# A change to a kernel

A Trainium2 kernel in Tile. Each change is traced through the code before it is run; then its result is given, and at the end why.

## The inputs

From the reference program:

~~~python
D_MODEL = 1024
BATCH = 1
SEQ = 512
DEPTH = 1
CHUNK = 64
N_MEM = 256
EPS = 1e-6
NEG_INF = -1e30
N_NORMS = 6
BRANCH_DIM = D_MODEL // 2
N_BRANCH = 3
HEAD_DIM = 64
A_Q_HEADS = BRANCH_DIM // HEAD_DIM
A_KV_HEADS = 2
A_GROUP = A_Q_HEADS // A_KV_HEADS
A_Q_DIM = A_Q_HEADS * HEAD_DIM
A_KV_DIM = A_KV_HEADS * HEAD_DIM
WINDOW = 128
WINDOW_CHUNKS = WINDOW // CHUNK
ATT_BLOCK = 128
SGU_CHUNK = 128
SGU_GROUPS = 4
SGU_DIM = BRANCH_DIM
SGU_GROUP_DIM = SGU_DIM // SGU_GROUPS
POOL_WINDOWS = (2, 4, 8, 16)
POOL_GROUPS = 4
POOL_DIM = BRANCH_DIM
POOL_GROUP_DIM = POOL_DIM // POOL_GROUPS
IN_SIZES = (A_Q_DIM, A_KV_DIM, A_KV_DIM, SGU_DIM, SGU_DIM, POOL_DIM, N_BRANCH * D_MODEL)
IN_DIM = A_Q_DIM + 2 * A_KV_DIM + 2 * SGU_DIM + POOL_DIM + N_BRANCH * D_MODEL
MEM_HEADS = 4
MEM_HEAD_DIM = 128
MEM_DIM = MEM_HEADS * MEM_HEAD_DIM
D_FF = 4 * D_MODEL
kernel_name = "hybrid_gated_parallel_streaming_trunk"
_drawn_inputs = setup_inputs
def setup_inputs(seed: int = 0) -> dict:
    key = jax.random.key(seed)
    ks = jax.random.split(key, 20)
    f32 = jnp.float32
    def dense(k, shape, fan_in):
        return jax.random.normal(k, shape, f32) * (fan_in ** -0.5)
    return {
        "x": jax.random.normal(ks[0], (BATCH, SEQ, D_MODEL), f32),
        "mem": jax.random.normal(ks[1], (BATCH, N_MEM, D_MODEL), f32),
        "g_norm": 1.0 + 0.1 * jax.random.normal(ks[2], (DEPTH, N_NORMS, D_MODEL), f32),
        "g_mem": 1.0 + 0.1 * jax.random.normal(ks[3], (DEPTH, D_MODEL), f32),
        "w_in": dense(ks[4], (DEPTH, D_MODEL, IN_DIM), D_MODEL),
        "attn_sinks": 0.5 * jax.random.normal(ks[5], (DEPTH, A_Q_HEADS), f32),
        "w_spatial": dense(ks[6], (DEPTH, SGU_GROUPS, SGU_CHUNK, SGU_CHUNK), SGU_CHUNK),
        "b_spatial": 1.0 + 0.1 * jax.random.normal(ks[7], (DEPTH, SGU_GROUPS, SGU_CHUNK), f32),
        "g_sgu": 1.0 + 0.1 * jax.random.normal(ks[8], (DEPTH, SGU_DIM), f32),
        "w_pool": dense(ks[9], (DEPTH, POOL_GROUPS, POOL_GROUP_DIM, POOL_GROUP_DIM), POOL_GROUP_DIM),
        "pool_scale": 1.0 + 0.1 * jax.random.normal(ks[10], (DEPTH, POOL_DIM), f32),
        "w_branch": dense(ks[11], (DEPTH, N_BRANCH, BRANCH_DIM, D_MODEL), BRANCH_DIM),
        "w_out": dense(ks[12], (DEPTH, D_MODEL, D_MODEL), D_MODEL),
        "w_q_mem": dense(ks[13], (DEPTH, D_MODEL, MEM_DIM), D_MODEL),
        "w_kv_mem": dense(ks[14], (DEPTH, D_MODEL, 2 * MEM_DIM), D_MODEL),
        "w_o_mem": dense(ks[15], (DEPTH, MEM_DIM, D_MODEL), MEM_DIM),
        "w_up": dense(ks[16], (DEPTH, D_MODEL, D_FF), D_MODEL),
        "w_down": dense(ks[17], (DEPTH, D_FF, D_MODEL), D_FF),
    }
def setup_inputs(seed=0):
    import zlib
    import numpy as np
    out = dict(_drawn_inputs(seed))
    spreads = {}
    factors = {'attn_sinks': 23.983}
    for name, (base, spread) in spreads.items():
        noise = np.random.default_rng([zlib.crc32(name.encode()), seed]).standard_normal(out[name].shape)
        drawn = base * np.exp(spread * noise) if base else spread * noise
        out[name] = __import__('jax').numpy.asarray(drawn.astype(out[name].dtype))
    for name, factor in factors.items():
        out[name] = (out[name] * factor).astype(out[name].dtype)
    return out
~~~

## The kernel

This version passes the check below. Parts that the changes do not touch are left out, as marked.

~~~python
import math
from contextlib import ExitStack
import numpy as np
import concourse.bass as bass
import concourse.tile as tile
from concourse import mybir
from concourse._compat import with_exitstack
F32 = mybir.dt.float32
F32R = mybir.dt.float32r
AF = mybir.ActivationFunctionType
ALU = mybir.AluOpType
AX = mybir.AxisListType
P = 128
D = 1024
S = 512
NT = S // P
KD = D // P
HALF = 256
M = 256
EPS = 1e-6
NEG = -8e30
NSLOT, NHALF, NBIG = 29, 9, 8
# ... lines 23 to 27 left out
UPK, UP0 = 4, 6
NPAIR = 4
# ... lines 30 to 35 left out
T_GATE = T_PC + 4
T_BR = T_GATE + 24
T_OUT = T_BR + 12
T_QM = T_OUT + 8
T_KM = T_QM + 4
T_VM = T_KM + 4
T_OM = T_VM + 4
T_UP = T_OM + 4
T_DN = T_UP + 32
START = (T_K, T_V, T_Q)
N_W = T_DN + 32
C_ID, C_MA, C_M0, C_RC = 0, 128, 384, 640
C_N = 656
# ... lines 49 to 55 stand in the diff
    sl = ctx.enter_context(tc.tile_pool(name="sl", bufs=1))
    pp = ctx.enter_context(tc.tile_pool(name="pp", bufs=8, space=bass.MemoryType.PSUM))
    cs = per.tile([P, C_N], F32, name="cs")
    vc = per.tile([P, V_N], F32, name="vc")
    ident = cs[:, C_ID:C_ID + P]
    ones = per.tile([P, 1], F32, name="ones")
    mhalf = per.tile([P, 4], F32, name="mhalf")
    nc.vector.memset(ones, 1.0)
    nc.vector.memset(mhalf, -0.5)
    def slot(name, dt=F32, shape=None):
        return sl.tile(shape or [P, S], dt, name=name, tag="slot", bufs=NSLOT)
# ... lines 67 to 74 stand in the diff
        return tuple(pool.tile([P, S], F32R, name=name + z, tag="act", bufs=2 * KD) for z in "hl")
    def bank(name="ps"):
        return pp.tile([P, 512], F32, name=name, tag="ps")
    keep = tc.keep_in_program_order
    def mm(*args, **kw):
        keep(nc.tensor.matmul(*args, **kw))
    def turn(o, i):
        keep(nc.tensor.transpose(o, i, ident))
    wdma = {}
    nparts = [0]
    def parts_of(name, shape=None):
        nparts[0] += 1
        pool, n = (late[0], NMORE) if late and nparts[0] % 4 == 0 else (wp, NRING)
        return tuple(pool.tile(shape or [P, 1024], F32R, name=f"w{c}{name}", tag=f"w{c}", bufs=n) for c in ("hi", "lo"))
    def wraw(i):
        return wp.tile([P, 1024], F32, name=f"wraw{i}", tag="wraw", bufs=2)
    def wtiles(i):
        return wraw(i), *parts_of(i)
    def wtile(i, fence=()):
        raw, hi, lo = wtiles(i)
        wdma[i] = nc.sync.dma_start(raw, wst[i]).ins
        with ExitStack() as c:
            for ins in fence:
                c.enter_context(tc.issue_after(ins))
            split(hi, lo, raw)
        return hi, lo
    def after(i, dst, src):
        with tc.issue_after(wdma[i]):
            nc.sync.dma_start(dst, src)
    def free(ins):
        return ins
    def split(hi, lo, src, order=free):
        return (order(nc.scalar.copy(hi, src)).ins,
                order(nc.vector.tensor_tensor(lo, src, hi.bitcast(F32), op=ALU.subtract)).ins)
    def split_scaled(hi, lo, src, g, order=free):
        order(nc.scalar.activation(hi, src, AF.Identity, scale=g))
        order(nc.vector.scalar_tensor_tensor(lo, src, g, hi.bitcast(F32), op0=ALU.mult, op1=ALU.subtract))
    def mm3(o, a, b, first, last):
        mm(o, lhsT=a[0], rhs=b[0], start=first, stop=False)
        mm(o, lhsT=a[0], rhs=b[1], start=False, stop=False)
        mm(o, lhsT=a[1], rhs=b[0], start=False, stop=last)
    def blk(w, j, n=P):
        return tuple(z[:, j * n:(j + 1) * n] for z in w)
    def cut(act, lo, hi):
        return tuple(z[:, lo:hi] for z in act)
    def halfcut(hf):
        return hf * HALF, (hf + 1) * HALF
    def gemm(w, act, j0, nk, ps, lo=0, hi=S):
        for k in range(nk):
            mm3(ps, blk(w, j0 + k), cut(act[k], lo, hi), k == 0, k == nk - 1)
    def sqacc(sacc, src, first, n, eng=None, order=free):
        if first:
            order(nc.scalar.activation(sacc, src, AF.Square))
        else:
            sq = half("sq") if n == HALF else slot("sq")
            order(nc.scalar.activation(sq, src, AF.Square))
            order((eng or nc.vector).tensor_tensor(sacc, sacc, sq, op=ALU.add))
    class Rstd:
        def __init__(self, sacc, n, dim=D):
            self.t = n // P
            ps = bank()
            for i in range(self.t):
                mm(ps[:, i:i + 1], lhsT=sacc[:, i * P:(i + 1) * P], rhs=ones, start=True, stop=True)
            ms, self.rs = tiny("ms"), sl.tile([P, 4], F32, name="rs", tag="rs", bufs=4)
            nc.vector.tensor_scalar(ms[:, :self.t], ps[:, :self.t], 1.0 / dim, EPS, op0=ALU.mult, op1=ALU.add)
            nc.gpsimd.tensor_tensor(self.rs[:, :self.t], ms[:, :self.t], mhalf[:, :self.t], op=ALU.pow)
        def spread(self):
            ps = bank()
            for i in range(self.t):
                mm(ps[:, i * P:(i + 1) * P], lhsT=self.rs[:, i:i + 1].broadcast_to([P, P]), rhs=ident,
                   start=True, stop=True)
            return ps[:, :self.t * P]
        def copied(self):
            n = self.t * P
            t = half("rb") if n == HALF else slot("rb")
            self.end = nc.vector.tensor_copy(t, self.spread()).ins
            return t
    with ExitStack() as c1:
        a = c1.enter_context(tc.tile_pool(name="a", bufs=1))
        def whole(name, dt=F32, shape=None):
            return a.tile(shape or [P, 4, HALF], dt, name=name, tag="s", bufs=8)
        rows2 = [a.tile([P, 2, S], F32, name=f"xr{i}", tag="wq", bufs=4) for i in range(4)]
        prob = {0: whole("s0")}
        warm, ps = slot("warm"), bank()
        nc.vector.memset(warm, 0.0)
        nc.scalar.activation(warm[:, P:2 * P], warm[:, :P], AF.Identity)
        for _ in range(WARM):
            mm(ps[:, :P], lhsT=warm[:, :P], rhs=warm[:, :P], start=True, stop=True)
        x0 = [slot(f"x0_{k}") for k in range(KD)]
        xg = [pair(f"xg{k}") for k in range(KD)]
# ... lines 165 to 190 left out
        def block(i, w=None, fence=()):
            ps = bank()
            gemm(w or wtile(i, fence), xg, 0, KD, ps)
            return ps
# ... lines 195 to 227 left out
        def products(n):
            ks = max(n - 1, 0) * P
# ... lines 230 to 238 left out
        def scores(i):
# ... lines 240 to 244 left out
            mx, ng, es, den, rd = (tiny(z) for z in ("mx", "ng", "es", "den", "rd"))
# ... lines 246 to 257 left out
        def normalised(i):
            es, den, rd = stats[i]
# ... lines 260 to 264 left out
        def turned(i):
            n, h = units[i]
            ptr[i] = tuple(whole(f"t{i}{z}", F32R, [P, 2, S]) for z in "hl")
            for kb in range(2 if n else 1):
                pt = bank()
# ... lines 270 to 272 left out
        def mixed(i):
            n, h = units[i]
            r = slice(h * 64, (h + 1) * 64)
            ks = max(n - 1, 0)
            po = bank()
# ... lines 278 to 319 left out
        for i in range(len(units) + LAG):
# ... lines 321 to 332 left out
            if i == 0:
                pt = bank()
# ... lines 335 to 358 left out
        nc.gpsimd.tensor_tensor(rsv, msv, mhalf, op=ALU.pow)
        def sub(o, p, q):
            nc.vector.tensor_tensor(o, p, q, op=ALU.subtract)
        def add(o, p, q):
            nc.vector.tensor_tensor(o, p, q, op=ALU.add)
        def mul(o, p, q):
            nc.vector.tensor_tensor(o, p, q, op=ALU.mult)
# ... lines 366 to 370 left out
        xs = {i: tuple(whole(f"x{i}{z}", F32R) for z in "hl") for i in (5, 7, 6, 3)}
        def quarters(j):
            lo, hi = rows2[j], rows2[2 + j]
# ... lines 374 to 398 left out
        wq, sg, acc, pss = {}, {}, {}, {}
        def quarter(n, ab, of="wq"):
# ... lines 401 to 411 left out
        def gready(n, i):
            if i == 1:
                src = wq[0]
            if i == 5:
                for pp in range(2):
                    add(wq[0][pp], wq[0][pp], wq[1][pp])
                src = wq[0]
            if i == 2:
                src = wq[2] = quarter(n, 2, "raw")
            if i == 6:
                src = wq[0]
            if i == 7:
                src = wq[1]
            if i == 4:
                for pp in range(2):
                    add(wq[0][pp], wq[0][pp], wq[2][pp])
                src = wq[0]
            if i == 3:
                src = quarter(n, 3, "raw")
            ws = []
# ... lines 432 to 473 left out
        def bunit(n, cc, t, ws):
# ... lines 475 to 477 left out
            if n == 0:
                acc[t, cc] = slot(f"acc{t}{cc}")
                nc.scalar.copy(acc[t, cc], ps)
            else:
                z = sg[t, cc]
                mul(z, z, ps)
                add(acc[t, cc], acc[t, cc], z)
        def bready(n, cc):
            return [wtile(T_BR + 4 * n + 2 * cc + p) for p in range(2)]
        def spatial():
            yb = quad("ybh"), quad("ybl")
            ys[1] = each(yb)
            for g in range(4):
                ps = bank()
                for n in range(NT):
                    mm(ps[:, n * P:(n + 1) * P], lhsT=vn[n][:, g * P:(g + 1) * P], rhs=wsT[:, g, :], start=True, stop=True)
                t = slot(f"sp{g}")
                nc.vector.tensor_tensor(t.rearrange("p (n i) -> p n i", n=NT), ps.rearrange("p (n i) -> p n i", n=NT),
                                        bsp[:, g:g + 1, :].broadcast_to([P, NT, P]), op=ALU.add)
                mul(t, t, u[:, g, :])
                split(*ys[1][g], t)
        def pooled():
            ps = [bank() for _ in range(4)]
            for g in range(4):
                mm(ps[g], lhsT=wpool[:, g, :], rhs=c[:, g, :], start=True, stop=True)
            yc = quad("ych"), quad("ycl")
            ys[2] = each(yc)
            for g in range(4):
                split_scaled(*ys[2][g], ps[g], vc[:, V_PS + g:V_PS + g + 1])
        mg = []
        def merged(hf):
            if not mg:
                mg.extend(pair(f"mg{k}") for k in range(KD))
            for k in range(0, KD, 2):
                pt = bank()
                for kk2 in range(2):
                    for tb in range(2):
# ... lines 515 to 521 stand in the diff
        got = {}
        def prepare(st):
            if st == ("B", 0, 1):
                quarters(0)
                for t in range(NT):
                    nc.vector.scalar_tensor_tensor(vn[t], vn[t], rsv[:, t:t + 1], gsg, op0=ALU.mult, op1=ALU.mult)
            if st == ("S",):
                quarters(1)
                gathered(0)
            if st[0] == "B":
                return bready(*st[1:])
            if st[0] == "G":
                return gready(*st[1:])
            if st[0] == "E":
                return bready(2, st[1])
        for n in range(-2, len(steps)):
            if n + 2 < len(steps):
                got[n + 2] = prepare(steps[n + 2])
            if n < 0:
                continue
            st = steps[n]
            if st[0] == "B":
                for t in range(NT):
                    bunit(*st[1:], t, got[n])
            if st[0] == "S":
                spatial()
            if st[0] == "P":
                pooled()
            if st[0] == "G":
                gproduct(*st[1:], got[n])
        e = got[len(steps) - 2], got[len(steps) - 1]
        for t in range(NT):
            for cc in range(2):
                bunit(2, cc, t, e[cc])
# ... lines 556 to 612 stand in the diff
        mt = {}
        def fetched(k):
            mt[k] = half(f"mt{k}")
            nc.gpsimd.dma_start(mt[k], memT[k * P:(k + 1) * P, :])
        def memory(k):
            if k + 4 < KD:
                fetched(k + 4)
            split_scaled(*mx[k], mt[k], vc[:, V_GM + k:V_GM + k + 1])
# ... lines 621 to 761 stand in the diff
        rel = {}
        def relu2(ps, i, lo, hi):
            g, a, j = i // 8, i % 8 // 4, i % 4
            if (g, a) not in rel:
                rel[g, a] = f.tile([P, NPAIR, S], F32, name=f"r{g}{a}", tag="r", bufs=2)
            z = rel[g, a][:, j, lo:hi]
            nc.scalar.activation(z, ps[:, :hi - lo], AF.Relu)
            nc.scalar.activation(z, z, AF.Square)
        def whole(name):
            return f.tile([P, 1024], F32, name=name, tag="q", bufs=8)
        qs = {}
        def loads(g, *quarters):
            for ab in quarters:
                for pp in range(2):
                    i = T_DN + 8 * g + 4 * ab[0] + 2 * ab[1] + pp
                    qs[g, ab, pp] = whole(f"q{ab[0]}{ab[1]}")
# ... lines 778 to 796 stand in the diff
            relu2(ps, j, 0, HALF)
        loads(0, (0, 0), (0, 1))
# ... lines 799 to 822 stand in the diff
            relu2(ps, i, 0, S)
        acc, sums = {}, {}
        def sub(o, p, q):
            nc.vector.tensor_tensor(o, p, q, op=ALU.subtract)
        def add(o, p, q):
            nc.vector.tensor_tensor(o, p, q, op=ALU.add)
        def halves(g, a):
            return rel[g, a][:, :, :HALF], rel[g, a][:, :, HALF:]
        def parts(src, name):
            act = parts_of(f"a{name}", [P, NPAIR, HALF])
            split(*act, src)
            return act
        def ready(g, i):
            def q(ab, pp):
                return qs[g, ab, pp]
            def new(name):
                sums[g, name] = f.tile([P, NPAIR, HALF], F32, name=name, tag="s", bufs=2)
                return sums[g, name]
            def plus(ab, of):
                for pp in range(2):
                    nc.gpsimd.dma_start(q(ab, pp), wst[T_DN + 8 * g + 4 * of[0] + 2 * of[1] + pp],
                                        accum_op=ALU.add)
            a0, a1 = halves(g, 0)
            if i == 1:
                first, second = a0, (0, 0)
            if i == 7:
                first, second = new("s3"), (0, 1)
                sub(first, a0, a1)
            if i > 1 and i != 7:
                b0, b1 = halves(g, 1)
            if i == 5:
                first, second = new("s1"), (0, 0)
                sub(first, b1, a1)
            if i == 6:
                first, second = new("s2"), (0, 0)
                add(first, sums[g, "s1"], a0)
            if i == 4:
                first, second = b1, (0, 0)
            if i == 3:
                first, second = sums[g, "s2"], (1, 1)
                sub(first, first, b0)
            if i == 2:
                first, second = b0, (1, 0)
            act, ws = parts(first, i), []
# ... lines 867 to 872 left out
            return act, ws
        def product(g, i, act, ws):
            for tb in range(2):
                ps = bank()
                for j in range(NPAIR):
                    mm3(ps, tuple(z[:, j, tb * P:(tb + 1) * P] for z in act), cut(ws[j // 2], j % 2 * 512, j % 2 * 512 + 512),
                        j == 0, j == NPAIR - 1)
                if g == 0:
                    acc[i, tb] = (slot(f"m{i}{tb}") if i not in (1, 7) else
                                  f.tile([P, S], F32, name=f"m{i}{tb}", tag="m", bufs=4))
                    nc.scalar.copy(acc[i, tb], ps)
                else:
                    add(acc[i, tb], acc[i, tb], ps)
        RESULT = {(0, 0): 2, (0, 1): 3, (1, 0): 4, (1, 1): 7}
        def combine():
            for tb in range(2):
                p = {n: acc[n, tb] for n in range(1, 8)}
                add(p[2], p[2], p[1])
# ... lines 891 to 896 left out
        xt, gy = {}, []
        def down(a, act, ws):
            for t in range(NT):
                hf, tb = divmod(t, 2)
                got, ms = [], None
                for lo, hi in ((0, 512), (512, 768), (768, 1024)) if a and t == NT - 1 else ((0, 512), (512, 1024)):
                    n, c = hi - lo, lo // 512
                    ps = bank()[:, :n]
                    for j in range(4):
                        x2 = cut(act[j], t * P, (t + 1) * P) if a else tuple(z[:, j, tb * P:(tb + 1) * P] for z in act[hf])
                        mm3(ps, x2, cut(ws[j], lo, hi), j == 0, j == 3)
                    yv = acc[RESULT[hf, c], tb][:, lo - 512 * c:hi - 512 * c]
# ... lines 909 to 915 stand in the diff
                            nc.vector.tensor_scalar_add(m2, s2, EPS)
                        else:
                            add(m2, s2, ms)
                        got.append((lo, hi, yv, yg))
                        ms = m2
# ... lines 921 to 932 stand in the diff
                steps += [("U", u - 4), ("U", u - 3), ("M", g, 1), ("U", u - 2), ("U", u - 1), ("M", g, 7)]
            steps += [("U", u), ("M", g, 5), ("U", u + 1), ("M", g, 6), ("U", u + 2), ("M", g, 4), ("U", u + 3),
                      ("M", g, 3), ("M", g, 2)]
        steps += [("C",)] + [("U", i) for i in range(28, 32)] + [("D", 0), ("D", 1)]
        def prepare(st):
            if st[0] == "U":
                return wtile(T_UP + st[1])
            if st[0] == "D":
                a = st[1]
                if a == 0:
                    gy.extend(slot(f"gy{c}") for c in range(2))
                    for c in range(2):
                        nc.sync.dma_start(gy[c], rows[0:1, 1032 + c * 512:1032 + (c + 1) * 512].broadcast_to([P, 512]))
                if a == 0:
                    act = [tuple(f.tile([P, NPAIR, HALF], F32R, name=f"e{c}", tag="q", bufs=8) for c in "hl")
                           for _ in range(2)]
                    for z, src in zip(act, halves(3, a)):
                        split(*z, src)
                else:
                    act = [pair(f"e{j}") for j in range(4)]
                    for j in range(4):
                        split(*act[j], rel[3, a][:, j, :])
                ws = [wtile(T_DN + 24 + 4 * a + j) for j in range(4)]
                if a == 0:
                    for t in range(NT):
                        xt[t] = whole(f"xt{t}")
                        nc.sync.dma_start(xt[t], xd[t * P:(t + 1) * P, :])
                return act, ws
            if st[0] == "M":
                g, i = st[1:]
                if st[1:] == (0, 1):
                    loads(0, (1, 1), (1, 0))
                got = ready(g, i)
                if i == 4 and g < 2:
                    loads(g + 1, (0, 0), (0, 1))
                if i == 2 and g < 2:
                    loads(g + 1, (1, 1), (1, 0))
                return got
        got = {}
        for n in range(-2, len(steps)):
            if n >= 0 and steps[n] == ("D", 0):
                got[n + 1] = prepare(steps[n + 1])
            if n + 2 < len(steps) and n + 2 != len(steps) - 1:
                got[n + 2] = prepare(steps[n + 2])
# ... lines 977 to 985 stand in the diff
            elif st[0] == "C":
                combine()
            else:
                down(st[1], *got.pop(n))
def _stationary(w, cols):
    k = w.shape[0] // P
    return [np.ascontiguousarray(w[:, c].reshape(k, P, P).transpose(1, 0, 2)).reshape(P, k * P) for c in cols]
def _stream(w_in, w_branch, w_out, w_q_mem, w_kv_mem, w_o_mem, w_up, w_down):
    r = np.arange
    blocks = lambda o, n: [r(o + i * P, o + (i + 1) * P) for i in range(n)]
# ... lines 996 to 1002 stand in the diff
    t += _stationary(w_in, blocks(768, 4))
    t += _stationary(w_in, blocks(1792, 4))
    for n in range(3):
        w = w_in[:, 2304 + n * D:2304 + (n + 1) * D]
        t += [two(w, 4 * a + 2 * p, c) for a in range(2) for c in range(2) for p in range(2)]
    for n in range(3):
        wb = w_branch[n]
# ... lines 1010 to 1020 stand in the diff
    return np.stack(t)
def _constants():
    c = np.zeros((P, C_N), np.float32)
    c[:, C_ID:C_ID + P] = np.eye(P)
    q = np.arange(P)[:, None] // 64
    k = np.arange(256)[None, :] // 64
    c[:, C_MA:C_MA + 256] = np.where((k <= q + 2) & (k >= q), 0.0, NEG)
    c[:, C_M0:C_M0 + 256] = np.where(k <= q, 0.0, NEG)
    c[:, C_RC:C_RC + 16] = 1.0 / (np.arange(16) + 1.0)
    return c
def kernel(**inputs):
    import concourse.bacc as bacc
    from concourse.bass_utils import run_bass_kernel_spmd
    v = {k: np.asarray(a) for k, a in inputs.items()}
    cols = lambda a: a.reshape(-1, P).T
# ... lines 1036 to 1048 stand in the diff
    nc = bacc.Bacc("TRN2", target_bir_lowering=False, num_devices=1)
    args = [nc.dram_tensor(k, a.shape, mybir.dt.from_np(a.dtype), kind="ExternalInput").ap()
            for k, a in arrays.items()]
    args.append(nc.dram_tensor("out", (S, D), F32, kind="ExternalOutput").ap())
    with tile.TileContext(nc) as tc:
        trunk(tc, *args)
    r = run_bass_kernel_spmd(nc, [arrays], core_ids=[0])
    return r.results[0]["out"][None]
~~~

## The check

Each version is built for the chip and then run in the instruction-level simulator with its race detector on. The run must end, and the outputs must be finite and agree with the reference within bounds. A version can fail by a data race, a semaphore race, a deadlock, NaN or inf, wrong values, a read of memory that it has not written, or a refusal by the build. The simulator fills memory that was never written with NaN and refuses most reads of bytes that still belong to an earlier tile. Tile gives a tile its slot at its first write; tiles of one tag take their slots in the order in which the code first writes them, while other ready work may be reordered; a deadlock over slots is found when the kernel is built. The race detector takes semaphore waits and drains, with what follows from them, as order. Queue order serves between TensorE's matmuls and transposes, except in the row-tile case below; on another engine it does not order a compute instruction's write after an earlier compute instruction's read, whatever the distance. It also counts as data races, when nothing orders them, two engines on one PSUM bank and 32-partition quadrant, reads included; two matmuls from different row tiles of one tiling mode into one bank and quadrant; and two Pool instructions in which different Q7 cores both read or both write the same 16 partitions, the cores being counted from each operand's start partition. A wait on an engine's compute instruction covers its earlier compute instructions. Most reads of SBUF or PSUM bytes last written under another tensor's name are refused, padding included.

## Change 1, to the kernel above

~~~diff
--- before.py
+++ after.py
@@ -49,7 +49,7 @@
 V_G, V_GM, V_PS = 0, 48, 56
 V_N = 60
 @with_exitstack
-def trunk(ctx: ExitStack, tc: tile.TileContext, xT, memT, wst, cst, vec, rows, wsp, wpl, out):
+def trunk(ctx: ExitStack, tc: tile.TileContext, xT, xt0, memT, wst, cst, vec, rows, wsp, wpl, out):
     nc = tc.nc
     per = ctx.enter_context(tc.tile_pool(name="per", bufs=1))
     wp = ctx.enter_context(tc.tile_pool(name="wp", bufs=1))
@@ -67,8 +67,8 @@
     late = []
     def half(name):
         return late[0].tile([P, HALF], F32, name=name, tag="half", bufs=NHALF)
-    def tiny(name):
-        return sl.tile([P, 4], F32, name=name, tag=name, bufs=3)
+    def tiny(name, bufs=3):
+        return sl.tile([P, 4], F32, name=name, tag=name, bufs=bufs)
     def pair(name, shape=None):
         return slot(name + "h", F32R, shape), slot(name + "l", F32R, shape)
     def pair_of(pool, name):
@@ -515,7 +515,8 @@
                         turn(pt[:, kk2 * HALF + tb * P:kk2 * HALF + (tb + 1) * P],
                              acc[2 * hf + tb, k // 4][:, (k % 4 + kk2) * P:(k % 4 + kk2 + 1) * P])
                 for kk2 in range(2):
-                    split(*cut(mg[k + kk2], *halfcut(hf)), pt[:, kk2 * HALF:(kk2 + 1) * HALF])
+                    end = split(*cut(mg[k + kk2], *halfcut(hf)), pt[:, kk2 * HALF:(kk2 + 1) * HALF])
+            return end[1]
         G = [1, 5, 2, 6, 7, 4, 3]
         steps = [("B", 0, 0), ("B", 0, 1), ("S",), ("P",)] + [("G", 0, i) for i in G] + [("G", 1, i) for i in G] + [
             ("B", 1, 0), ("B", 1, 1)] + [("G", 2, i) for i in G] + [("E", 0), ("E", 1)]
@@ -556,57 +557,37 @@
                 if (t, cc) == (2, 0):
                     merged(0)
     late.append(ctx.enter_context(tc.tile_pool(name="late", bufs=1)))
-    x = [slot(f"x{k}") for k in range(KD)]
-    for k in range(KD):
-        after(T_BR + 9, x[k], xT[k * P:(k + 1) * P, :])
+    x = {}
     def gvec(i, k):
         return vc[:, V_G + i * KD + k:V_G + i * KD + k + 1]
-    class Boundary:
-        def __init__(self, big, w0, act, nk, gi, xg):
-            self.big, self.w0, self.act, self.nk, self.gi, self.xg = big, w0, act, nk, gi, xg
-            self.ws, self.yg, self.sa, self.sb, self.r, self.rb, self.rx = ({} for _ in range(7))
-        def block(self, hf, d0, d1):
-            nk, per = self.nk, KD // self.nk
-            for d in range(d0, d1):
-                if hf == 0 and d % per == 0:
-                    self.ws[d // per] = wtile(self.w0 + d // per)
-                if d == 0:
-                    self.sa[hf] = half("sa")
-                if d % 4 == 0:
-                    self.yg[hf, d // 4] = self.big(f"yg{hf}{d}")
-            pss = {d: bank() for d in range(d0, d1)}
-            for ks in ((0, nk - 1), (nk - 1, nk)):
-                for d in range(d0, d1):
-                    for k in range(*ks):
-                        mm3(pss[d][:, :HALF], blk(self.ws[d // per], (d % per) * nk + k),
-                            cut(self.act[k], *halfcut(hf)), k == 0, k == nk - 1)
-            for d in range(d0, d1):
-                ps = pss[d][:, :HALF]
-                sqacc(self.sa[hf], ps, d == 0, HALF)
-                nc.scalar.activation(self.yg[hf, d // 4][:, d % 4, :], ps, AF.Identity, scale=gvec(self.gi, d))
-        def gemm(self, hf, d0=0, d1=KD):
-            for d in range(d0, d1, 2):
-                self.block(hf, d, d + 2)
-        def sums(self, hf):
-            self.r[hf] = Rstd(self.sa[hf], HALF)
-        def norm(self, hf, d0=0, d1=KD):
-            lo, hi = halfcut(hf)
-            if d0 == 0:
-                self.rb[hf] = self.r[hf].spread()
-                self.sb[hf] = half("sb")
-            rb = self.rb[hf]
-            for d in range(d0, d1):
-                yg, xs = self.yg[hf, d // 4][:, d % 4, :], x[d][:, lo:hi]
-                nc.vector.tensor_tensor(yg, yg, rb, op=ALU.mult)
-                nc.vector.tensor_tensor(xs, xs, yg, op=ALU.add)
-                split_scaled(*cut(self.xg[d], lo, hi), xs, gvec(self.gi + 1, d))
-                sqacc(self.sb[hf], xs, d == 0, HALF, nc.gpsimd)
-        def xsums(self, hf):
-            self.rx[hf] = Rstd(self.sb[hf], HALF)
+    def rstd(ss, name):
+        ms, rs = tiny("ms")[:, 0:1], tiny(name, NT)[:, 0:1]
+        nc.vector.scalar_tensor_tensor(ms, ss[:, 0:1], EPS, ss[:, 1:2], op0=ALU.add, op1=ALU.add)
+        nc.gpsimd.tensor_tensor(rs, ms, mhalf[:, 0:1], op=ALU.pow)
+        return rs
+    def squares(ss, c, src):
+        nc.scalar.activation(slot("sq"), src, AF.Square, scale=1.0 / 32, accum_out=ss[:, c:c + 1])
+    def residual(t, ss, yg):
+        rs = rstd(ss, "ry")
+        for c in range(2):
+            nc.vector.scalar_tensor_tensor(x[t][c], yg[c], rs, x[t][c], op0=ALU.mult, op1=ALU.add)
+        ss = tiny("sx")
+        for c in range(2):
+            squares(ss, c, x[t][c])
+        return rstd(ss, "rx")
+    def by_channel(hf, dst, gi):
+        for k in range(0, KD, 2):
+            pt = bank()
+            for j in range(2):
+                for tb in range(2):
+                    turn(pt[:, j * HALF + tb * P:j * HALF + (tb + 1) * P],
+                         x[2 * hf + tb][k // 4][:, (k % 4 + j) * P:(k % 4 + j + 1) * P])
+            for j in range(2):
+                split_scaled(*cut(dst[k + j], *halfcut(hf)), pt[:, j * HALF:(j + 1) * HALF], gvec(gi, k + j))
     with ExitStack() as c2:
         m = c2.enter_context(tc.tile_pool(name="m", bufs=1))
-        def big(name, dt=F32):
-            return m.tile([P, 4, HALF], dt, name=name, tag="big", bufs=NBIG)
+        def big(name, dt=F32, shape=None):
+            return m.tile(shape or [P, 4, HALF], dt, name=name, tag="big", bufs=NBIG)
         ssm = half("ssm")
         mh = [(big(f"mh{i}", F32R), big(f"ml{i}", F32R)) for i in range(2)]
         mx = [tuple(z[:, k % 4, :] for z in mh[k // 4]) for k in range(KD)]
@@ -621,141 +602,137 @@
             sqacc(ssm, mt[k], k == 0, M, nc.gpsimd)
         for k in range(4):
             fetched(k)
+        def grow(name, at):
+            g = big(name, F32, [P, 1024])
+            nc.sync.dma_start(g, rows[0:1, at:at + 1024].broadcast_to([P, 1024]))
+            return g
+        g1, ygs, sss, rx = grow("g1", 2056), {}, {}, {}
+        wout = {}
+        yg0 = [big(f"yg{i}", F32, [P, 2, S]) for i in range(2)]
+        def projected(c, t):
+            ps = bank()
+            for k in range(KD):
+                mm3(ps, cut(mg[k], t * P, (t + 1) * P), blk(wout[c, k // 2], k % 2, 512), k == 0, k == KD - 1)
+            if c == 0:
+                sss[t] = tiny("sy", NT)
+            squares(sss[t], c, ps)
+            ygs[t, c] = slot("yg") if c else yg0[t // 2][:, t % 2, :]
+            mul(ygs[t, c], ps, g1[:, c * 512:(c + 1) * 512])
+            if c:
+                rx[t] = residual(t, sss[t], (ygs[t, 0], ygs[t, 1]))
         xm = [pair_of(m, f"xm{k}") for k in range(KD)]
-        first = Boundary(big, T_OUT, mg, KD, 1, xm)
-        for d in range(0, KD, 2):
-            first.gemm(0, d, d + 2)
-            if d == 0:
-                merged(1)
-            memory(d)
-            memory(d + 1)
-        first.gemm(1, 0, 2)
-        first.sums(0)
-        first.gemm(1, 2, 4)
-        first.norm(0, 0, 4)
+        for c in range(2):
+            for p in range(4):
+                wout[c, p] = wtile(T_OUT + 4 * c + p)
+            for t in range(NT):
+                projected(c, t)
+                if (c, t) == (0, 0):
+                    with tc.issue_after(merged(1)):
+                        for i in range(NT):
+                            x[i] = [slot(f"x{i}{j}") for j in range(2)]
+                            for j in range(2):
+                                nc.sync.dma_start(x[i][j], xt0[i * P:(i + 1) * P, j * 512:(j + 1) * 512])
+                memory(4 * c + t)
         rm = Rstd(ssm, M)
-        first.gemm(1, 4, 6)
-        first.norm(0, 4, 8)
-        first.gemm(1, 6, 8)
+        by_channel(0, xm, 2)
+        km = [pair(f"km{h}", [P, 2, M]) for h in range(2)]
         rbm = rm.copied()
-        qm = [pair(f"qm{h}") for h in range(4)]
-        wqm, rbx = [wtile(T_QM + h) for h in range(4)], {}
-        def qsplit(hf, h, ps):
-            t = half("qt")
-            nc.vector.tensor_tensor(t, ps[:, :HALF], rbx[hf], op=ALU.mult)
-            split(*cut(qm[h], *halfcut(hf)), t)
-        pss = [bank() for _ in range(4)]
-        for k in range(KD):
-            for h in range(4):
-                mm3(pss[h][:, :HALF], blk(wqm[h], k), cut(xm[k], 0, HALF), k == 0, k == KD - 1)
-            if k == 1:
-                first.sums(1)
-            if k == 2:
-                first.xsums(0)
-            if k == 4:
-                first.norm(1)
-        rbx[0] = first.rx[0].copied()
-        for h in range(4):
-            qsplit(0, h, pss[h])
-        km = [pair(f"km{h}", [P, 2, M]) for h in range(2)]
         def keys(h):
             ps = bank()
             gemm(wtile(T_KM + h), mx, 0, KD, ps[:, :M], 0, M)
             t = half("kt")
             nc.vector.tensor_tensor(t, ps[:, :M], rbm, op=ALU.mult)
             split(*(z[:, h % 2, :] for z in km[h // 2]), t)
+        for h in range(3):
+            keys(h)
+        by_channel(1, xm, 2)
+        keys(3)
+        sc = 1.0 / math.sqrt(128.0)
+        qm, vm, om = {}, {}, {}
+        wvm, sx, ptm = [], {}, {}
+        rsc = [per.tile([P, NT], F32, name=f"rsc{i}") for i in range(2)]
+        for t in range(NT):
+            for z, f in zip(rsc, (sc, -sc)):
+                nc.vector.tensor_scalar_mul(z[:, t:t + 1], rx[t], f)
+        def act(name, shape=None, dt=F32R):
+            return m.tile(shape or [P, S], dt, name=name, tag="act", bufs=2 * KD)
         def queries(h):
             ps = bank()
-            gemm(wqm[h], xm, 0, KD, ps[:, :HALF], HALF, S)
-            if h == 0:
-                rbx[1] = first.rx[1].copied()
-            qsplit(1, h, ps)
-        vm, wvm = [pair(f"vm{t}") for t in range(2)], []
-        pvm = {}
-        def values(t, k0, k1):
+            gemm(wtile(T_QM + h), xm, 0, KD, ps)
+            qm[h] = pair(f"qm{h}")
+            split(*qm[h], ps)
+        def mscores(t, hp):
+            sx[t, hp] = bank()
+            for j in range(2):
+                h = 2 * hp + j
+                mm3(sx[t, hp][:, j * 256:(j + 1) * 256], cut(qm[h], t * P, (t + 1) * P),
+                    tuple(z[:, j, :] for z in km[hp]), True, True)
+        def softmax(t, hp):
+            ng, den, rd = (tiny(z)[:, 0:2] for z in ("ng", "den", "rd"))
+            ps = sx[t, hp].rearrange("p (j k) -> p j k", j=2)
+            s = sx[t, hp] = act(f"sx{t}{hp}", [P, 2, M], F32) if hp else slot(f"sx{t}{hp}", F32, [P, 2, M])
+            nc.vector.tensor_reduce(ng, ps, op=ALU.max, axis=AX.X)
+            nc.vector.tensor_scalar_mul(ng, ng, rsc[1][:, t:t + 1])
+            for j in range(2):
+                nc.scalar.activation(s[:, j, :], ps[:, j, :], AF.Exp, bias=ng[:, j:j + 1], scale=rsc[0][:, t:t + 1],
+                                     accum_out=den[:, j:j + 1])
+            nc.vector.reciprocal(rd, den)
+            mul(s, s, rd.unsqueeze(2).broadcast_to([P, 2, M]))
+        def values(t):
             if not wvm:
                 wvm.extend(wtile(T_VM + i) for i in range(4))
-            if k0 == 0:
-                pvm[t] = bank()
-            for k in range(k0, k1):
-                mm3(pvm[t], cut(mx[k], t * P, (t + 1) * P), blk(wvm[k // 2], k % 2, 512), k == 0, k == KD - 1)
-            if k1 == KD:
-                split_scaled(*vm[t], pvm[t], rm.rs[:, t:t + 1])
-        sc = 1.0 / math.sqrt(128.0)
-        om = [pair(f"om{h}") for h in range(4)]
-        sx, ptm, omend = {}, {}, {}
-        def mscores(t):
-            sx[t] = [bank() for _ in range(2)]
-            for h in range(4):
-                mm3(sx[t][h // 2][:, h % 2 * 256:(h % 2 + 1) * 256], cut(qm[h], t * P, (t + 1) * P),
-                    tuple(z[:, h % 2, :] for z in km[h // 2]), True, True)
-        def softmax(t):
-            ng, den, rd = tiny("ng"), tiny("den"), tiny("rd")
-            for hp in range(2):
-                ps = sx[t][hp].rearrange("p (j k) -> p j k", j=2)
-                hs = slice(2 * hp, 2 * hp + 2)
-                s = sx[t][hp] = slot(f"sx{t}{hp}", F32, [P, 2, 256])
-                nc.vector.tensor_reduce(ng[:, hs], ps, op=ALU.max, axis=AX.X)
-                nc.vector.tensor_scalar_mul(ng[:, hs], ng[:, hs], -sc)
-                for j in range(2):
+            ps = bank()
+            for k in range(KD):
+                mm3(ps, cut(mx[k], t * P, (t + 1) * P), blk(wvm[k // 2], k % 2, 512), k == 0, k == KD - 1)
+            vm[t] = pair(f"vm{t}")
+            split_scaled(*vm[t], ps, rm.rs[:, t:t + 1])
+        def mturned(hp):
+            for j in range(2):
+                for kb in range(2):
+                    pt = bank()
+                    for t in range(NT):
+                        turn(pt[:, t * P:(t + 1) * P], sx[t, hp][:, j, kb * P:(kb + 1) * P])
                     h = 2 * hp + j
-                    nc.scalar.activation(s[:, j, :], ps[:, j, :], AF.Exp, bias=ng[:, h:h + 1], scale=sc,
-                                         accum_out=den[:, h:h + 1])
-                nc.vector.reciprocal(rd[:, hs], den[:, hs])
-                nc.vector.tensor_tensor(s, s, rd[:, hs].unsqueeze(2).broadcast_to([P, 2, 256]), op=ALU.mult)
-        def mturned(t):
-            hf, tt = divmod(t, 2)
-            if tt == 0:
-                ptm[hf] = [(big(f"pmh{hf}{kb}", F32R), big(f"pml{hf}{kb}", F32R)) for kb in range(2)]
+                    ptm[h, kb] = tuple(z(f"p{h}{kb}{i}") for i, z in enumerate([lambda n: slot(n, F32R)] * 2 if hp else [act] * 2))
+                    split(*ptm[h, kb], pt)
+        def mmixed(h):
+            po = bank()
             for kb in range(2):
-                pt = bank()
-                for h in range(4):
-                    turn(pt[:, h * P:(h + 1) * P], sx[t][h // 2][:, h % 2, kb * P:(kb + 1) * P])
-                split(*(z[:, :, tt * P:(tt + 1) * P] for z in ptm[hf][kb]), pt.rearrange("p (h i) -> p h i", h=4))
-        def mmixed(hf):
-            for h in range(4):
-                po = bank()
-                for kb in range(2):
-                    mm3(po[:, :HALF], cut(vm[kb], h * P, (h + 1) * P), tuple(z[:, h, :] for z in ptm[hf][kb]),
-                        kb == 0, kb == 1)
-                omend[hf] = split(*cut(om[h], *halfcut(hf)), po[:, :HALF])
+                mm3(po, cut(vm[kb], h * P, (h + 1) * P), ptm[h, kb], kb == 0, kb == 1)
+            om[h] = act(f"om{h}h"), act(f"om{h}l")
+            split(*om[h], po)
+        for hp in range(2):
+            for h in (2 * hp, 2 * hp + 1):
+                queries(h)
+            for t in range(NT):
+                mscores(t, hp)
+            for t in range(NT):
+                softmax(t, hp)
+        values(0)
+        mturned(0)
+        values(1)
+        for h in range(2):
+            mmixed(h)
+        mturned(1)
+        for h in range(2, 4):
+            mmixed(h)
+        g3, rx3 = grow("g3", 3080), {}
         xf = [pair(f"xf{k}") for k in range(KD)]
-        second = Boundary(big, T_OM, om, 4, 3, xf)
-        for h in range(4):
-            keys(h)
-            if h == 2:
-                first.xsums(1)
-        queries(0)
-        queries(1)
-        mscores(0)
-        softmax(0)
-        queries(2)
-        queries(3)
-        mscores(1)
-        softmax(1)
-        values(0, 0, 8)
-        mturned(0)
-        values(1, 0, 4)
-        mturned(1)
-        values(1, 4, 8)
-        mscores(2)
-        mmixed(0)
-        softmax(2)
-        mscores(3)
-        softmax(3)
-        second.gemm(0, 0, 4)
-        mturned(2)
-        second.gemm(0, 4, 6)
-        mturned(3)
-        second.gemm(0, 6, 8)
-        mmixed(1)
-        second.sums(0)
-        second.gemm(1, 0, 2)
-        second.norm(0, 0, 1)
-        for d in range(2, KD, 2):
-            second.gemm(1, d, d + 2)
-            second.norm(0, d - 1, d + 1)
-        second.norm(0, 7, 8)
+        wom = [wtile(T_OM + i) for i in range(4)]
+        omend = {}
+        for t in range(NT):
+            ss, ps, yg = tiny("sy", NT), [bank() for _ in range(2)], big(f"yo{t}", F32, [P, 2, S])
+            for hs in ((0, 3), (3, 4)):
+                for c in range(2):
+                    for h in range(*hs):
+                        mm3(ps[c], cut(om[h], t * P, (t + 1) * P), blk(wom[2 * c + h // 2], h % 2, 512), h == 0, h == 3)
+            for c in range(2):
+                squares(ss, c, ps[c])
+                omend[t] = nc.vector.tensor_tensor(yg[:, c, :], ps[c], g3[:, c * 512:(c + 1) * 512], op=ALU.mult).ins
+            rx3[t] = residual(t, ss, (yg[:, 0, :], yg[:, 1, :]))
+            if t == 2:
+                pass
+        by_channel(0, xf, 4)
     with ExitStack() as c3:
         f = c3.enter_context(tc.tile_pool(name="f", bufs=1))
         dr = c3.enter_context(tc.tile_pool(name="dr", bufs=1, space=bass.MemoryType.DRAM))
@@ -778,19 +755,14 @@
                     wdma[i] = nc.sync.dma_start(qs[g, ab, pp], wst[i]).ins
                     if ab == (0, 1):
                         nc.gpsimd.dma_start(qs[g, ab, pp], wst[i + 4], accum_op=ALU.add)
-        wup = [wtile(T_UP + i, omend[0 if i < 2 else 1]) for i in range(UP0)]
+        wup = [wtile(T_UP + i) for i in range(UP0)]
         pss = [bank() for _ in range(UPK)]
         for k in range(KD):
             for j in range(UPK):
                 mm3(pss[j][:, :HALF], blk(wup[j], k), cut(xf[k], 0, HALF), k == 0, k == KD - 1)
-            if k == 2:
-                second.sums(1)
-            if k == 3:
-                second.xsums(0)
-            if k == 4:
-                second.norm(1)
         for i in range(UPK):
             relu2(pss[i], i, 0, HALF)
+        by_channel(1, xf, 4)
         for j in range(UPK, UP0):
             ps = bank()
             gemm(wup[j], xf, 0, KD, ps[:, :HALF], 0, HALF)
@@ -799,24 +771,15 @@
         for j in range(UP0):
             ps = bank()
             gemm(wup[j], xf, 0, KD, ps[:, :HALF], HALF, S)
-            if j == 0:
-                second.xsums(1)
             relu2(ps, j, HALF, S)
-        rq = [per.tile([P, 4], F32, name=f"rq{hf}") for hf in range(2)]
-        rq32 = [per.tile([P, 4], F32, name=f"rqs{hf}") for hf in range(2)]
-        for hf in range(2):
-            r = second.rx[hf].rs[:, :2]
-            nc.vector.tensor_tensor(rq[hf][:, :2], r, r, op=ALU.mult)
-            nc.vector.tensor_scalar_mul(rq32[hf][:, :2], rq[hf][:, :2], 1.0 / 32)
         xd = dr.tile([S, D], F32, name="xd")
-        def xturned(t):
-            xs = whole(f"xs{t}")
+        for t in range(NT):
             for c in range(2):
-                pt = bank()
-                for j in range(4):
-                    turn(pt[:, j * P:(j + 1) * P], x[4 * c + j][:, t * P:(t + 1) * P])
-                nc.scalar.copy(xs[:, c * 512:(c + 1) * 512], pt)
-            nc.sync.dma_start(xd[t * P:(t + 1) * P, :], xs)
+                nc.sync.dma_start(xd[t * P:(t + 1) * P, c * 512:(c + 1) * 512], x[t][c])
+        rq, rq32 = (per.tile([P, NT], F32, name=z) for z in ("rq", "rq32"))
+        for t in range(NT):
+            nc.vector.tensor_tensor(rq[:, t:t + 1], rx3[t], rx3[t], op=ALU.mult)
+        nc.vector.tensor_scalar_mul(rq32, rq, 1.0 / 32)
         def up(i, w):
             ps = bank()
             gemm(w, xf, 0, KD, ps)
@@ -909,7 +872,7 @@
                     add(yv, yv, ps)
                     if a:
                         s2, m2 = tiny("s2")[:, 0:1], tiny("m2")[:, 0:1]
-                        nc.scalar.activation(slot("sq")[:, :n], yv, AF.Square, scale=rq32[hf][:, tb:tb + 1], accum_out=s2)
+                        nc.scalar.activation(slot("sq")[:, :n], yv, AF.Square, scale=rq32[:, t:t + 1], accum_out=s2)
                         yg = slot("yg")[:, :n]
                         nc.vector.tensor_tensor(yg, yv, gy[c][:, lo - 512 * c:hi - 512 * c], op=ALU.mult)
                         if ms is None:
@@ -921,12 +884,12 @@
                 if a:
                     rs, rr = tiny("rst")[:, 0:1], tiny("rr")[:, 0:1]
                     nc.gpsimd.tensor_tensor(rs, ms, mhalf[:, 0:1], op=ALU.pow)
-                    nc.vector.tensor_tensor(rr, rs, rq[hf][:, tb:tb + 1], op=ALU.mult)
+                    nc.vector.tensor_tensor(rr, rs, rq[:, t:t + 1], op=ALU.mult)
                     for lo, hi, yv, yg in got:
                         nc.vector.scalar_tensor_tensor(yv, yg, rr, xt[t][:, lo:hi], op0=ALU.mult, op1=ALU.add)
                         if hi % 512 == 0:
                             nc.sync.dma_start(out[t * P:(t + 1) * P, hi - 512:hi], acc[RESULT[hf, hi // 512 - 1], tb])
-        steps = [("X", 0), ("X", 1), ("U", 6), ("M", 0, 1), ("X", 2), ("U", 7), ("X", 3), ("M", 0, 7)]
+        steps = [("U", 6), ("M", 0, 1), ("U", 7), ("M", 0, 7)]
         for g in range(3):
             u = 8 * g + 8
             if g:
@@ -977,9 +940,7 @@
             if n < 0:
                 continue
             st = steps[n]
-            if st[0] == "X":
-                xturned(st[1])
-            elif st[0] == "U":
+            if st[0] == "U":
                 up(st[1], got.pop(n))
             elif st[0] == "M":
                 product(st[1], st[2], *got.pop(n))
@@ -996,7 +957,6 @@
     heads = [np.concatenate([r(b * 64, b * 64 + 64), r((4 + b) * 64, (4 + b) * 64 + 64)]) for b in range(4)]
     moving = lambda w: [np.ascontiguousarray(w[2 * i * P:2 * (i + 1) * P].reshape(2, P, 512).transpose(1, 0, 2))
                         .reshape(P, 1024) for i in range(4)]
-    pairs = lambda t: [np.concatenate(t[i:i + 2], axis=1) for i in range(0, len(t), 2)]
     two = lambda w, k, c: np.concatenate([w[(k + j) * P:(k + j + 1) * P, c * 512:(c + 1) * 512] for j in range(2)], axis=1)
     t = _stationary(w_in, heads + blocks(512, 2))
     t += moving(w_in[:, 1280:1792])
@@ -1010,11 +970,11 @@
         if n == 0:
             wb = wb[np.concatenate(heads)]
         t += [two(wb, 2 * p, c) for c in range(2) for p in range(2)]
-    t += _stationary(w_out, blocks(0, 8))
+    t += [two(w_out, 2 * p, c) for c in range(2) for p in range(4)]
     t += _stationary(w_q_mem, blocks(0, 4))
     t += _stationary(w_kv_mem, blocks(0, 4))
     t += moving(w_kv_mem[:, 512:])
-    t += pairs(_stationary(w_o_mem, blocks(0, 8)))
+    t += [two(w_o_mem, 2 * p, c) for c in range(2) for p in range(2)]
     t += _stationary(w_up, blocks(0, 32))
     t += [two(w_down, 8 * g + 4 * a + 2 * p, c) for g in range(3) for a in range(2) for c in range(2) for p in range(2)]
     t += [w_down[i * P:(i + 1) * P] for i in range(24, 32)]
@@ -1036,13 +996,14 @@
     w = {k: v[k][0] for k in ("w_in", "w_branch", "w_out", "w_q_mem", "w_kv_mem", "w_o_mem", "w_up", "w_down")}
     arrays = {
         "xT": np.ascontiguousarray(v["x"][0].T),
+        "xt0": np.ascontiguousarray(v["x"][0]),
         "memT": np.ascontiguousarray(v["mem"][0].T),
         "wst": _stream(**w),
         "cst": _constants(),
         "vec": np.ascontiguousarray(np.concatenate(
             [cols(v["g_norm"][0]), cols(v["g_mem"][0]), cols(v["pool_scale"][0])], axis=1)),
         "rows": np.concatenate([v["attn_sinks"][0], v["b_spatial"][0].reshape(-1), v["g_sgu"][0],
-                                v["g_norm"][0, 5]])[None, :],
+                                v["g_norm"][0, 5], v["g_norm"][0, 1], v["g_norm"][0, 3]])[None, :],
         "wsp": np.ascontiguousarray(v["w_spatial"][0].transpose(2, 0, 1)),
         "wpl": np.ascontiguousarray(v["w_pool"][0].transpose(1, 0, 2)),
     }
~~~

### Trace

1. Hunks in diff order.
 - `trunk` takes `xt0`, and `tiny` takes `bufs`.
 - `merged` returns its last Vector split.
 - `x` changes from eight channel-major slots to `x[t][c]`, token-major. `Boundary` goes; `rstd`, `squares`, `residual`, `by_channel` arrive, with small tags `sy`, `ry`, `rx` (4 each) and `sx` (3).
 - Memory stage: `g1`, `yg0`, `g3`, `yo{t}` in `big`; `sx`, `ptm`, `om` in `act` or `slot`; `rsc` in `per`.
 - FF stage: `by_channel(1, xf, 4)` after `relu2`, the `xd` stores straight from `x`, `rq`/`rq32` as [P,4], and no `X` steps.
 - Host: `w_out` and `w_o_mem` packed by `two`, `rows` longer, `xt0` added.

2. Host layout. `rows` is 8 + 512 + 512 + 1024 = 2056, then `g_norm[1]` at 2056 and `g_norm[3]` at 3080; `grow` reads exactly those. `two(w_out, 2*p, c)` lands at `T_OUT + 4*c + p`, holding rows (2p+j)·128, which is what `blk(wout[c, k // 2], k % 2, 512)` wants. `w_o_mem` gives index 2c+p, matched by `wom[2 * c + h // 2]`. Counts stay 8 and 4, so `T_QM` and `T_UP` do not move. The `arrays` order xT, xt0, memT, wst agrees with the signature.

3. Norm arithmetic. `squares` uses scale 1/32, so each half sums y²/1024; `ms = (ss0 + EPS) + ss1`, then pow −0.5. `residual` computes (y·g)·rs + x. `by_channel` scales by `gvec(2, ·)` and `gvec(4, ·)`, the old `gi + 1` for gi 1 and 3. Its column (k%4+j)·128 of `x[2*hf+tb][k//4]` is channel block k+j, since k is even. Correct.

4. Is q still normalised? `qm` is raw, so `rx[t]` must enter later. Rows of `mscores` are tokens, and `rsc[0][:, t]` = sc·rx, `rsc[1]` = −sc·rx. `ng` = max·(−sc·rx), and the Exp has scale sc·rx with bias ng, so its argument is at most about 0. rx is positive, so the max commutes. `km` carries `rbm`. No overflow, and the values are right.

5. Mixing. `mturned` puts token block t of head h, key block kb, at columns t·128; `mmixed` contracts keys with `vm[kb]` columns h·128, giving [dim, token]. `om[h]` is then stationary for output tokens. Down: `rq[:, t:t+1]` with t = 2hf+tb equals the old pair of indices.

6. `with tc.issue_after(merged(1))` holds a Vector instruction, while the block traces only SP loads. The edge applies to instructions on the Vector engine, so it orders nothing. Is order needed? `x` goes into `slot` tiles, whose reuse Tile guards, and `residual` reads them through tracked dependencies. The missing edge is only timing.

7. `slot`, 29 buffers, during the projection. mg 16 + acc 8 = 24 before `merged(1)`. In code order: sq for (0,0), then eight `x`. `acc[0..1]` free after `merged(0)`, `acc[2..3]` after `merged(1)`, and those turns precede `projected(0,1)` on TensorE and need no new slot, since `merged(0)` already wrote every mg tile. Later mg 16 + x 8 = 24, leaving five for `yg` and sq. The three squares and one `yg` of one t fit, and retire without anything later in the tag.

8. `slot` in attention. x 8 + km 4 + qm(0,1) 4 + sx0 4 = 20; for hp = 1, qm(2,3) brings at most 24. Then vm 4 is added, km and qm retire after the last `mscores`, and sx0 after `mturned(0)`. At `mturned(1)`: x 8 + vm 4 + ptm 8 = 20. At xf: x 8 + xf 16 = 24 plus sq. In FF: xf 16 + ten `m` slots = 26, once x is released by the `xd` stores and `by_channel(1)`, both earlier in code. No cycle.

9. `act`, 16 buffers. xm fills all 16 and ends at `queries(3)`; that precedes the four `sx{t}1` writes. Then 4 + ptm(hp 0) 8 + om(0,1) 4 = 16. om(2,3) needs four more: ptm(hp 0) dies in `mmixed(0)` and `mmixed(1)`, and sx1 dies in `mturned(1)`, both earlier. Closed.

10. `big`, 8 buffers. mh/ml 4 + g1 + yg0 2 = 7; g3 is the eighth. `yo0` needs the slot of some finished tile: g1 and yg0 end by `projected(1, 3)`, mh in `keys` and `values(1)`, all already behind. After that g3 + four `yo` = 5. All are 4 KiB.

11. `half`, 9: ssm, at most five mt, sq, then rb and kt. Small tags: `sy` has four live between c = 0 and c = 1, with 4 buffers. `rx` has four, read by `rsc` before the next four are written; rx3 lives until `rq`. `ms`, `sx`, `ng` turn over with three. Growth is 15 small tiles, roughly half a KiB even at 32 bytes each; the pool total cannot be formed because `NRING` and `NMORE` are left out.

12. Weight rings. `wout` holds four per c, where the old `Boundary` held eight across both halves. wvm 4, wom 4 and wup 6 match the earlier demand, and the call count of `parts_of` before each is the same, so the every-fourth choice falls alike. Dropping the fence on `wup` removes a NoSync preference only; data order comes from tile dependencies.

13. PSUM. Eight banks: `mscores` takes four, freed by `softmax` before the next group's need; the output loop takes two per t. In `projected`, ScalarE squares and VectorE multiplies the same bank; the Trainium skill's PSUM page says such a pair collides even as reads. Tile tracks one tile's bank between two engines and serialises them, so it closes. Two column groups in one bank (`mscores`) are complete groups in turn, at disjoint columns, so the `first_mm` clear harms nothing.

14. Steps without `X`. Index 5 is M(0,5), prepared at n = 3 before step 3 runs; it reads `rel[0, 1]` blocks 2 and 3, written by U6 (n = 0) and U7 (n = 2). M(0,1) reads U0..U3, both halves done in the prologue. Two M steps with a U between are live together, as in the later steady pattern. The `q` tag loses the four `xs` tiles, so it is only looser.

15. Legality and names. [P,1] Pool pow on SBUF operands; stt with one PSUM input and one SBUF `hi`; Exp with pointer scale and bias. `for z, f in zip` rebinds `f` before the pool `f` exists. `c` is rebound after `pooled` ran. `mul` remains bound. `xd` is written whole, four token blocks by two halves, before the `xt` loads.

16. No fault was found. The riskiest access is the reuse of `act` by `sx{t}1` and `om`, closed by xm's last read in `queries(3)` and ptm's in `mmixed(0)` and `mmixed(1)`. What remains open is space and ring sizes in unprinted lines. The forecast is a pass.

Verdict before the run: it passes the check (chance of passing: 80 in 100).

### Result

The version passed the check.

## Why change 1 passed

A near version deadlocked:

~~~text
DeadlockException: Deadlock detected!
Tile sy_3041 (needed by I-3043, InstActivation from kernel.py::571) is waiting for a slot of tag 'sy' (without tag= or offset=, a tile's tag is its name) of pool 'sl' (bufs=3); all of that tag's slots are held by sy_2899, sy_2969, sy_3005.
Tile wraw72_3798 (needed by I-3801, InstDMACopy from kernel.py::95) is waiting for a slot of tag 'wraw' of pool 'wp' (bufs=2); all of that tag's slots are held by wraw70_3786, wraw71_3792.
[cut]
~~~

From that version to this one (the hunks that bear on the fault; 3 others are left out):

~~~diff
--- before.py
+++ after.py
@@ -68,6 +68,6 @@
     def half(name):
         return late[0].tile([P, HALF], F32, name=name, tag="half", bufs=NHALF)
-    def tiny(name):
-        return sl.tile([P, 4], F32, name=name, tag=name, bufs=3)
+    def tiny(name, bufs=3):
+        return sl.tile([P, 4], F32, name=name, tag=name, bufs=bufs)
     def pair(name, shape=None):
         return slot(name + "h", F32R, shape), slot(name + "l", F32R, shape)
@@ -557,12 +558,9 @@
                     merged(0)
     late.append(ctx.enter_context(tc.tile_pool(name="late", bufs=1)))
-    x = [[slot(f"x{t}{c}") for c in range(2)] for t in range(NT)]
-    for t in range(NT):
-        for c in range(2):
-            after(T_BR + 9, x[t][c], xt0[t * P:(t + 1) * P, c * 512:(c + 1) * 512])
+    x = {}
     def gvec(i, k):
         return vc[:, V_G + i * KD + k:V_G + i * KD + k + 1]
-    def rstd(ss):
-        ms, rs = tiny("rm")[:, 0:1], tiny("rr")[:, 0:1]
+    def rstd(ss, name):
+        ms, rs = tiny("ms")[:, 0:1], tiny(name, NT)[:, 0:1]
         nc.vector.scalar_tensor_tensor(ms, ss[:, 0:1], EPS, ss[:, 1:2], op0=ALU.add, op1=ALU.add)
         nc.gpsimd.tensor_tensor(rs, ms, mhalf[:, 0:1], op=ALU.pow)
@@ -571,5 +569,5 @@
         nc.scalar.activation(slot("sq"), src, AF.Square, scale=1.0 / 32, accum_out=ss[:, c:c + 1])
     def residual(t, ss, yg):
-        rs = rstd(ss)
+        rs = rstd(ss, "ry")
         for c in range(2):
             nc.vector.scalar_tensor_tensor(x[t][c], yg[c], rs, x[t][c], op0=ALU.mult, op1=ALU.add)
@@ -577,5 +575,5 @@
         for c in range(2):
             squares(ss, c, x[t][c])
-        return rstd(ss)
+        return rstd(ss, "rx")
     def by_channel(hf, dst, gi):
         for k in range(0, KD, 2):
@@ -617,5 +615,5 @@
                 mm3(ps, cut(mg[k], t * P, (t + 1) * P), blk(wout[c, k // 2], k % 2, 512), k == 0, k == KD - 1)
             if c == 0:
-                sss[t] = tiny("sy")
+                sss[t] = tiny("sy", NT)
             squares(sss[t], c, ps)
             ygs[t, c] = slot("yg") if c else yg0[t // 2][:, t % 2, :]
~~~

The place most easily broken is the lifetime of the small sum tiles across the two column passes. The loop is `for c in range(2)` outside `for t in range(NT)`. `projected(0, t)` writes column 0 of `sss[t]`, and that tile is last read by `residual` in `projected(1, t)`. The `c == 0` pass must therefore write `sss[0]` to `sss[3]` before any is released: four live tiles of tag `sy`.

The near version used `tiny("sy")` with `bufs=3`. Its message shows that count: `sy_3041`, needed by an `InstActivation` (likely the fourth `squares` of the first pass), waits while three other `sy` tiles hold every slot. The `wraw72` entry is likely a follow-on, since weight loads queue behind the stalled work. `sss[t] = tiny("sy", NT)` gives four slots.

A similar count arises in `rstd`. In code order its results `rx[t]` stay live until the `rsc` loop after all four tokens. In the near version `ry` and `rx` values shared tag `rr` with three slots, which in code order `rx[0]` to `rx[2]` hold at the fourth `residual`; the `rsc` reads that free them do not depend on that `residual`, so they may be reordered ahead of it (not run). `tiny(name, NT)` with separate tags `ry` and `rx` gives each four slots.

That tiles of one tag share `bufs` slots is shown by the code's tags and the message; that a slot is freed only after the last accessor of its tile is Tile's rule, which the message does not state.

On a chip. No chip run of this version is shown, and a pass in the simulator leaves that open.

The trace in hindsight. The forecast was right. Step 11 decided it: "`sy` has four live between c = 0 and c = 1, with 4 buffers", and `rx` likewise four, read by `rsc` before the next four.

Step 12's "the call count of `parts_of` before each is the same" holds for the tiles it names, but not for `T_KM` and `T_QM`. Within this stage the four `T_KM` tiles had 12 calls before them (8 `T_OUT`, 4 `T_QM`) and now have 8; the `T_QM` tiles had 8 and now have 12. Both shifts are multiples of 4, so the every-fourth choice still falls alike.

The pass settles the space and ring doubts of steps 11 and 16, which rested on left-out lines, `NRING` and `NMORE` among them.

To carry over. When a loop is reordered so that a per-token tile is written in one pass and last read in a later pass, count the tiles live at the turn against the `bufs` of their tag, small statistics included, and count separately results kept until after the loop.
